# A change to a kernel

A Trainium2 kernel in Tile. Each change is traced through the code before it is run; then its result is given, and at the end why.

## The inputs

From the reference program:

~~~python
D_MODEL = 1024
BATCH = 1
SEQ = 2048
DEPTH = 1
DEC_BATCH = 1
DEC_SEQ = 256
PAST_LEN = 128
D_PLE = 256
CHUNK = 64
N_DIR = 2
EPS = 1e-6
GLA_HEADS = 4
GLA_KEY = D_MODEL // 2
GLA_VAL = D_MODEL
GLA_DK = GLA_KEY // GLA_HEADS
GLA_DV = GLA_VAL // GLA_HEADS
GLA_RANK = 16
GLA_TAU = 16.0
SSD_WIDTH = D_MODEL
SSD_HEADDIM = 64
SSD_HEADS = SSD_WIDTH // SSD_HEADDIM
SSD_GROUPS = 4
SSD_HPG = SSD_HEADS // SSD_GROUPS
SSD_STATE = 128
SSD_CONV = 5
SSD_XBC = SSD_WIDTH + 2 * SSD_GROUPS * SSD_STATE
MIX_WIDTH = GLA_VAL + SSD_WIDTH
SPLIT_SIZES = (GLA_KEY, GLA_KEY, GLA_VAL, GLA_VAL, N_DIR * GLA_RANK,
               SSD_WIDTH, SSD_XBC, N_DIR * SSD_HEADS)
IN_WIDTH = (2 * GLA_KEY + 2 * GLA_VAL + N_DIR * GLA_RANK
            + SSD_WIDTH + SSD_XBC + N_DIR * SSD_HEADS)
kernel_name = "hybrid_gla_ssd_parallel_encoder"
_drawn_inputs = setup_inputs
def setup_inputs(seed: int = 0) -> dict:
    key = jax.random.key(seed)
    ks = jax.random.split(key, 24)
    nrm = jax.random.normal
    f32 = jnp.float32
    dt0 = jnp.exp(jax.random.uniform(ks[12], (DEPTH, N_DIR, SSD_HEADS), f32,
                                     float(np.log(1e-3)), float(np.log(1e-1))))
    return {
        "x_prompt": nrm(ks[0], (BATCH, SEQ, D_MODEL), f32),
        "x_sample": nrm(ks[1], (DEC_BATCH, DEC_SEQ, D_MODEL), f32),
        "p_prompt": nrm(ks[2], (DEPTH, BATCH, SEQ, D_PLE), f32),
        "p_sample": nrm(ks[3], (DEPTH, DEC_BATCH, DEC_SEQ, D_PLE), f32),
        "norm_g": 1.0 + 0.02 * nrm(ks[4], (DEPTH, D_MODEL), f32),
        "w_in": nrm(ks[5], (DEPTH, D_MODEL, IN_WIDTH), f32) * D_MODEL ** -0.5,
        "w_gla_gate": nrm(ks[6], (DEPTH, N_DIR, GLA_RANK, GLA_KEY), f32) * GLA_RANK ** -0.5,
        "b_gla_gate": 0.1 * nrm(ks[7], (DEPTH, N_DIR, GLA_KEY), f32),
        "gla_onorm_g": 1.0 + 0.02 * nrm(ks[8], (DEPTH, GLA_DV), f32),
        "conv_w": nrm(ks[9], (DEPTH, SSD_CONV, SSD_XBC), f32) * SSD_CONV ** -0.5,
        "conv_b": 0.02 * nrm(ks[10], (DEPTH, SSD_XBC), f32),
        "dt_bias": dt0 + jnp.log(-jnp.expm1(-dt0)),
        "a_log": jnp.log(jax.random.uniform(ks[11], (DEPTH, N_DIR, SSD_HEADS), f32, 1.0, 16.0)),
        "d_skip": 1.0 + 0.1 * nrm(ks[13], (DEPTH, SSD_HEADS), f32),
        "ssd_norm_g": 1.0 + 0.02 * nrm(ks[14], (DEPTH, SSD_WIDTH), f32),
        "w_out": nrm(ks[15], (DEPTH, MIX_WIDTH, D_MODEL), f32) * MIX_WIDTH ** -0.5,
        "w_ple_gate": nrm(ks[16], (DEPTH, D_MODEL, D_MODEL), f32) * D_MODEL ** -0.5,
        "w_ple_proj": nrm(ks[17], (DEPTH, D_PLE, D_MODEL), f32) * D_PLE ** -0.5,
        "ple_norm_g": 1.0 + 0.02 * nrm(ks[18], (DEPTH, D_MODEL), f32),
        "final_norm_g": 1.0 + 0.02 * nrm(ks[19], (D_MODEL,), f32),
    }
def setup_inputs(seed=0):
    import zlib
    import numpy as np
    out = dict(_drawn_inputs(seed))
    spreads = {}
    factors = {'norm_g': 2.942,
     'b_gla_gate': 4.23,
     'gla_onorm_g': 23.759,
     'conv_b': 20.976,
     'ssd_norm_g': 42.888,
     'ple_norm_g': 200.0,
     'final_norm_g': 22.763,
     'd_skip': 63.655}
    for name, (base, spread) in spreads.items():
        noise = np.random.default_rng([zlib.crc32(name.encode()), seed]).standard_normal(out[name].shape)
        drawn = base * np.exp(spread * noise) if base else spread * noise
        out[name] = __import__('jax').numpy.asarray(drawn.astype(out[name].dtype))
    for name, factor in factors.items():
        out[name] = (out[name] * factor).astype(out[name].dtype)
    return out
~~~

## The kernel

This version passes the check below. Parts that the changes do not touch are left out, as marked.

~~~python
import math
from contextlib import ExitStack
import concourse.bass as bass
import concourse.tile as tile
from concourse import mybir
from concourse._compat import with_exitstack
F32 = mybir.dt.float32
F32R = mybir.dt.float32r
AF = mybir.ActivationFunctionType
ALU = mybir.AluOpType
PSUM = bass.MemoryType.PSUM
DRAM = bass.MemoryType.DRAM
P = 128
T = 256
C = 128
NBP, NBS = 8, 1
NB = NBP + NBS
NT = NB * T
KT = 8
NH = 4
EPS = 1e-6
TAU = 16.0
QS = 128 ** -0.5
CLAMP = -70.0 * TAU
@with_exitstack
def hybrid(ctx, tc, xT, pT, wsec, wsmall, wlast, wproj, wgate, bgate, norm_g, gla_g,
           conv_w, conv_b, dt_bias, a_log, d_skip, ssd_g, ple_g, fin_g, out):
    nc = tc.nc
    ve, sc, po, te, sy = nc.vector, nc.scalar, nc.gpsimd, nc.tensor, nc.sync
    const = ctx.enter_context(tc.tile_pool(name="const", bufs=1))
    dram = ctx.enter_context(tc.tile_pool(name="scratch", bufs=1, space=DRAM))
    wpool = ctx.enter_context(tc.tile_pool(name="wpool", bufs=1))
    upool = ctx.enter_context(tc.tile_pool(name="upool", bufs=1))
    pp = ctx.enter_context(tc.tile_pool(name="pp", bufs=1, space=PSUM))
    def bank(tag, shape, name):
        return pp.tile(shape, F32, name=name, tag=tag, bufs=3 if tag == "pj" else 5)
    uD = [dram.tile([P, KT, T], F32, name=f"uD{b}") for b in range(NB)]
    cumD = [dram.tile([P, NH, 2, T], F32, name=f"cumD{b}") for b in range(NB)]
    fbD = [dram.tile([32, T], F32, name=f"fbD{b}") for b in range(NB)]
    ebD = [dram.tile([32, T], F32, name=f"ebD{b}") for b in range(NB)]
    mixD = [[dram.tile([P, 2, T], F32, name=f"mixD{b}_{s}") for s in range(8)] for b in range(NB)]
    ssD = [[dram.tile([1, T], F32, name=f"ssD{b}_{s}") for s in range(8)] for b in range(NB)]
    zD = [dram.tile([P, 2, T], F32, name=f"zD{b}") for b in range(NB)]
    UD = [[dram.tile([P, 2, T], F32, name=f"UD{b}_{q}") for q in range(2)] for b in range(NB)]
    hD = [dram.tile([P, KT, T], F32, name=f"hD{b}") for b in range(NB)]
    h1D = [dram.tile([P, KT, T], F32, name=f"h1D{b}") for b in range(NB)]
    ident = const.tile([P, P], F32, name="ident")
    po.memset(ident, 0.0)
    po.affine_select(out=ident, in_=ident, compare_op=ALU.not_equal, fill=1.0, base=0,
                     pattern=[[-1, P]], channel_multiplier=1)
    ones = const.tile([P, P], F32, name="ones")
    ve.memset(ones, 1.0)
    mask = const.tile([P, 2, C], F32, name="mask")
    po.memset(mask, 0.0)
    po.affine_select(out=mask[:, 0, :], in_=mask[:, 0, :], compare_op=ALU.is_gt, fill=1.0, base=0,
                     pattern=[[-1, C]], channel_multiplier=1)
    po.affine_select(out=mask[:, 1, :], in_=mask[:, 1, :], compare_op=ALU.is_ge, fill=1.0, base=0,
                     pattern=[[1, C]], channel_multiplier=-1)
    floor = const.tile([P, C], F32, name="floor")
    ve.memset(floor, CLAMP)
    zero32 = const.tile([32, C], F32, name="zero32")
    ve.memset(zero32, 0.0)
    eps = const.tile([P, 1], F32, name="eps")
    ve.memset(eps, EPS)
    eps4 = const.tile([P, 1], F32, name="eps4")
    ve.memset(eps4, 4.0 * EPS)
    def vec(name, src, shape, scale=None):
        t = const.tile(shape, F32, name=name)
        sy.dma_start(t, src)
        if scale is not None:
            ve.tensor_scalar(t, t, scale, None, ALU.mult)
        return t
    g_in = vec("g_in", norm_g, [P, KT])
    g_gla = vec("g_gla", gla_g, [P, 2], 0.5)
    g_ssd = vec("g_ssd", ssd_g, [P, KT])
    g_ple = vec("g_ple", ple_g, [P, KT], 0.5)
    g_fin = vec("g_fin", fin_g, [P, KT])
    cw = vec("cw", conv_w, [P, 16, 5], 0.5)
    cb = vec("cb", conv_b, [P, 16], 0.5)
    bg = vec("bg", bgate, [P, 2, NH])
    dsk = vec("dsk", d_skip, [P, KT])
    dtb = vec("dtb", dt_bias, [32, 1])
    alog = vec("alog", a_log, [32, 1])
    aneg = const.tile([32, 1], F32, name="aneg")
    sc.activation(aneg, alog, AF.Exp)
    ve.tensor_scalar(aneg, aneg, -1.0, None, ALU.mult)
    dirm = const.tile([32, 2], F32, name="dirm")
    po.memset(dirm, 1.0)
# ... lines 89 to 92 left out
    tm = const.tile([P, 2 * NB, 96], F32, name="tm")
    def split(raw, hi, lo, lo_eng):
        sc.activation(hi, raw, AF.Copy)
        lo_eng.tensor_tensor(lo, raw, hi.bitcast(F32), ALU.subtract)
    def walloc(tag, shape, name, bufs, dt):
        return wpool.tile(shape, dt, name=name, tag=tag, bufs=bufs)
    def load_w(src, tag, alloc=None):
        halves = []
        for kh in range(2):
            raw = upool.tile([P, 4, T], F32, name=f"wr_{tag}_{kh}", tag="uraw", bufs=2)
            sy.dma_start(raw, src[kh])
            hi, lo = ((alloc or walloc)(f"w{q}", [P, 4, T], f"w{q}_{tag}_{kh}", 8, F32R) for q in ("h", "l"))
            split(raw, hi, lo, ve)
            halves.append((hi, lo))
        return halves
    def new_u(name):
        return [tuple(upool.tile([P, 4, T], F32R, name=f"{name}_{q}{kh}", tag=f"u{q}", bufs=3)
                      for q in ("h", "l")) for kh in range(2)]
    def load_u(src, name):
        u = new_u(name)
        for kh in range(2):
            raw = upool.tile([P, 4, T], F32, name=f"{name}_r{kh}", tag="uraw", bufs=2)
            sy.dma_start(raw, src[:, 4 * kh:4 * kh + 4, :])
            split(raw, u[kh][0], u[kh][1], po)
        return u
    def mm3(outs, lhs, rhs, nk=KT):
        for k in range(nk):
            (lh, ll), (rh, rl) = lhs(k), rhs(k)
            te.matmul(outs, lhsT=lh, rhs=rh, start=(k == 0), stop=False, skip_group_check=True)
            te.matmul(outs, lhsT=lh, rhs=rl, start=False, stop=False, skip_group_check=True)
            te.matmul(outs, lhsT=ll, rhs=rh, start=False, stop=(k == nk - 1), skip_group_check=True)
    def wcols(w, f):
        return lambda k: tuple(t[:, k % 4, f * P:(f + 1) * P] for t in w[k // 4])
    def wfull(w):
        return lambda k: tuple(t[:, k % 4, :] for t in w[k // 4])
    def ucols(u, c=None):
        if c is None:
            return lambda k: tuple(t[:, k % 4, :] for t in u[k // 4])
        return lambda k: tuple(t[:, k % 4, c * C:(c + 1) * C] for t in u[k // 4])
    def proj_f(w, u, name):
        ps = bank("pj", [P, 2, T], name)
        for f in range(2):
            mm3(ps[:, f, :], wcols(w, f), ucols(u))
        return ps
    def proj_t(w, u, name):
        ps = bank("pj", [P, 2, T], name)
        for c in range(2):
            mm3(ps[:, c, :], ucols(u, c), wfull(w))
        return ps
    def rstd(ss, r, n, e):
        sc.activation(r, ss, AF.Sqrt, bias=e[:, 0:1], scale=1.0 / n)
        ve.reciprocal(r, r)
    def sum_k(sq, s, eng):
        eng.tensor_tensor(sq[:, 0:4, :], sq[:, 0:4, :], sq[:, 4:8, :], ALU.add)
        eng.tensor_tensor(sq[:, 0:2, :], sq[:, 0:2, :], sq[:, 2:4, :], ALU.add)
        eng.tensor_tensor(s, sq[:, 0, :], sq[:, 1, :], ALU.add)
    def seq_edges(b):
        return b in (0, NBP), b in (NBP - 1, NB - 1)
    with ExitStack() as mctx:
        mp = mctx.enter_context(tc.tile_pool(name="mix", bufs=1))
        def tmp(tag, shape, name, bufs, dt=F32):
            return mp.tile(shape, dt, name=name, tag=tag, bufs=bufs)
# ... lines 155 to 168 left out
        def prep(b):
            nm = f"p{b}"
            xs, sums = [], []
            for kh in range(2):
                x = tmp("t4k", [P, 4, T], f"{nm}x{kh}", 4)
                sy.dma_start(x, xT[b][:, 4 * kh:4 * kh + 4, :])
                sq = upool.tile([P, 4, T], F32, name=f"{nm}sq{kh}", tag="uraw", bufs=2)
# ... lines 176 to 187 left out
            for kh in range(2):
                x = xs[kh]
                for k in range(4):
                    ve.scalar_tensor_tensor(x[:, k, :], x[:, k, :], g_in[:, 4 * kh + k:4 * kh + k + 1], r, ALU.mult,
                                            ALU.mult)
                sy.dma_start(uD[b][:, 4 * kh:4 * kh + 4, :], x)
                split(x, u[kh][0], u[kh][1], po)
            return u
        def prep_gates(b, u):
            nm = f"g{b}"
            ps = bank("pj", [64, T], nm + "ps")
            mm3(ps, lambda k: (wsm[0][:, k, :], wsm[1][:, k, :]), ucols(u))
            lr = tmp("t1k", [96, T], nm + "lr", 7, F32R)
            sc.activation(lr[32:64], ps[32:64], AF.Copy)
            sc.activation(lr[64:96], ps[32:64], AF.Copy)
            ve.tensor_tensor(lr[0:32], ps[32:64], lr[32:64].bitcast(F32), ALU.subtract)
            xd = tmp("t1k", [32, T], nm + "xd", 7)
            ve.tensor_scalar(xd, ps[0:32], dtb[:, 0:1], None, ALU.add)
            ed = tmp("t1k", [32, T], nm + "ed", 7)
            sc.activation(ed, xd, AF.Abs)
            sc.activation(ed, ed, AF.Exp, scale=-1.0)
            for hp in range(2):
                e = tmp("t4k", [P, 2, 2, T], f"{nm}e{hp}", 4)
                m = tmp("t4k", [P, 2, 2, T], f"{nm}m{hp}", 4)
                for hh in range(2):
                    h = 2 * hp + hh
                    pg = bank("pm", [P, 2, T], f"{nm}pg{h}")
                    for d in range(2):
                        te.matmul(pg[:, d, :], lhsT=wg[:, d, h * P:(h + 1) * P], rhs=lr, start=True, stop=True)
                        sc.activation(e[:, hh, d, :], pg[:, d, :], AF.Abs, bias=bg[:, d, h:h + 1])
                        ve.tensor_scalar(m[:, hh, d, :], pg[:, d, :], bg[:, d, h:h + 1], 0.0, ALU.add, ALU.min)
                sc.activation(e, e, AF.Exp, scale=-1.0)
                sc.activation(e, e, AF.Ln, bias=1.0)
                if hp == 0:
                    sc.activation(ed, ed, AF.Ln, bias=1.0)
                po.tensor_tensor(m, m, e, ALU.subtract)
                for hh in range(2):
                    for c in range(2):
                        f = m[:, hh, 0, c * C:(c + 1) * C]
                        ve.tensor_tensor_scan(e[:, hh, 0, c * C:(c + 1) * C], f, floor, 0.0, ALU.add, ALU.max)
                        rev = lambda t: bass.AP(t.tensor, t[:, hh, 1, c * C + C - 1:c * C + C].offset,
                                                [list(t.ap[0]), [-1, C]])
                        ve.tensor_tensor_scan(rev(e), rev(m), floor, 0.0, ALU.add, ALU.max)
                sy.dma_start(cumD[b][:, 2 * hp:2 * hp + 2], e)
            st = tmp("t1k", [96, T], nm + "st", 7)
            ve.scalar_tensor_tensor(ed, xd, 0.0, ed, ALU.max, ALU.add)
            ve.tensor_copy(st[32:64], ed)
            ad = tmp("t1k", [32, T], nm + "ad", 7)
            ve.tensor_scalar(ad, ed, aneg[:, 0:1], None, ALU.mult)
            fw = tmp("t1k", [32, T], nm + "fw", 7)
            tl = tmp("t1k", [32, T], nm + "tl", 7)
            for c in range(2):
                cs = slice(c * C, (c + 1) * C)
                ve.tensor_tensor_scan(fw[:, cs], ad[:, cs], zero32, 0.0, ALU.add, ALU.add)
                rev = lambda t: bass.AP(t.tensor, t[:, c * C + C - 1:c * C + C].offset, [list(t.ap[0]), [-1, C]])
                ve.tensor_tensor_scan(rev(tl), rev(ad), zero32, 0.0, ALU.add, ALU.add)
            ve.tensor_scalar(tl, tl, dirm[:, 1:2], None, ALU.mult)
            ve.scalar_tensor_tensor(st[0:32], fw, dirm[:, 0:1], tl, ALU.mult, ALU.add)
            for c in range(2):
                cs = slice(c * C, (c + 1) * C)
                sc.activation(tl[:, cs], st[0:32, cs], AF.Exp, scale=-1.0, bias=fw[:, c * C + C - 1:c * C + C])
            ve.tensor_tensor(st[64:96], tl, ed, ALU.mult)
            ex = tmp("t1k", [32, T], nm + "ex", 7)
            sc.activation(ex, st[0:32], AF.Exp)
            sy.dma_start(fbD[b], st[0:32])
            sy.dma_start(ebD[b], ex)
            pt = bank("pm", [P, 2, 96], nm + "pt")
            for c in range(2):
                te.transpose(pt[:, c, :], st[:, c * C:(c + 1) * C], ident[0:96, 0:96])
            sc.activation(tm[:, 2 * b:2 * b + 2, :], pt, AF.Copy)
        class Sec:
            def __init__(self, i):
                self.i, self.kind, self.h = i, "gs"[i % 2], i // 2
                self.d1 = i % 2
                self.y1, self.U, self.qd, self.ac = {}, {}, {}, {}
                self.S = {0: None, 1: None}
                self.ms = self.h if self.kind == "g" else NH + self.h
        def chunks(d):
            return (0, 1) if d == 0 else (1, 0)
        def fresh(d, b, c):
            first, last = seq_edges(b)
            return (first and c == 0) if d == 0 else (last and c == 1)
        def storage(s, b):
            nm = f"s{s.i}b{b}"
            s.y1[b] = tmp("y1", [P, 2, 2, C], nm + "y1", 10)
            s.U[b] = tmp("U", [P, 2, T], nm + "U", 3)
            s.qd[b] = tmp("qd", [P, T], nm + "qd", 10)
            s.ac[b] = tmp("ac", [P, 2, 4], nm + "ac", 11)
        def new_state(s, d, nm):
            return tmp("S", [P, T], nm, 4)
        def state_step(s, d, b, c, a, U, nm):
            old = None if fresh(d, b, c) else s.S[d]
            S = new_state(s, d, nm)
            if old is None:
                ve.tensor_copy(S, U)
            elif s.kind == "g":
                ve.scalar_tensor_tensor(S, old, a, U, ALU.mult, ALU.add)
            else:
                ve.tensor_tensor(S.rearrange("p (r e) -> p r e", e=64), old.rearrange("p (r e) -> p r e", e=64),
                                 a.unsqueeze(2).to_broadcast([P, 4, 64]), ALU.mult)
                ve.tensor_tensor(S, S, U, ALU.add)
            s.S[d] = S
        def gla_first(s, b, pq, v):
            nm = f"s{s.i}b{b}f"
            d1, d2 = s.d1, 1 - s.d1
            storage(s, b)
            cm = tmp("t2k", [P, 2, T], nm + "cm", 9)
            sy.dma_start(cm, cumD[b][:, s.h])
            E = tmp("t2k", [P, 2, T], nm + "E", 9)
            En = tmp("t2k", [P, 2, T], nm + "En", 9)
            sc.activation(E, cm, AF.Exp, scale=1.0 / TAU)
            sc.activation(En, cm, AF.Exp, scale=-1.0 / TAU)
            q1 = tmp("t1k", [P, T], nm + "q1", 7)
            qt = {d1: q1, d2: s.qd[b]}
            for d in range(2):
                ve.scalar_tensor_tensor(qt[d], pq[:, 0, :], QS, E[:, d, :], ALU.mult, ALU.mult)
            kt = tmp("t2k", [P, 2, T], nm + "kt", 9)
            ve.tensor_tensor(kt, pq[:, 1, :].unsqueeze(1).to_broadcast([P, 2, T]), En, ALU.mult)
            kh = tmp("t2k", [P, 2, T], nm + "kh", 9)
            acol = lambda d, c: E[:, d, c * C + (C - 1) * (1 - d):c * C + (C - 1) * (1 - d) + 1]
            for d in range(2):
                for c in range(2):
                    ve.tensor_scalar(kh[:, d, c * C:(c + 1) * C], kt[:, d, c * C:(c + 1) * C], acol(d, c), None, ALU.mult)
            for c in range(2):
                ve.tensor_copy(s.ac[b][:, c, 0:1], acol(d2, c))
            pa = bank("pm", [P, 2, 2, C], nm + "pa")
            for c in range(2):
                for d in range(2):
                    cs = slice(c * C, (c + 1) * C)
                    te.matmul(pa[:, c, d, :], lhsT=kt[:, d, cs], rhs=qt[d][:, cs], start=True, stop=True,
                              skip_group_check=True)
            am = tmp("t2k", [P, 2, 2, C], nm + "am", 9)
            ve.tensor_tensor(am, pa, mask.unsqueeze(1).to_broadcast([P, 2, 2, C]), ALU.mult)
            att = tmp("t1k", [P, 2, C], nm + "att", 7)
            po.tensor_tensor(att, am[:, :, 0, :], am[:, :, 1, :], ALU.add)
            pt = bank("pm", [P, 2, 2, C], nm + "pt")
            for d in range(2):
                for c in range(2):
                    te.transpose(pt[:, d, c, :], kh[:, d, c * C:(c + 1) * C], ident)
            kT = tmp("t2k", [P, 2, 2, C], nm + "kT", 9)
            sc.activation(kT, pt, AF.Copy)
            py = bank("pm", [P, 2, 2, C], nm + "py")
            for c in chunks(d1):
                cs = slice(c * C, (c + 1) * C)
                pu = bank("pm", [P, 2, T], f"{nm}pu{c}")
                for d in (d1, d2):
                    te.matmul(pu[:, d, :], lhsT=kT[:, d, c, :], rhs=v[:, c, :], start=True, stop=True,
                              skip_group_check=True)
                inter = not fresh(d1, b, c)
                for f in range(2):
                    te.matmul(py[:, c, f, :], lhsT=v[:, c, f * P:(f + 1) * P], rhs=att[:, c, :], start=True,
                              stop=not inter, skip_group_check=True)
                    if inter:
                        te.matmul(py[:, c, f, :], lhsT=s.S[d1][:, f * P:(f + 1) * P], rhs=q1[:, cs], start=False,
                                  stop=True, skip_group_check=True)
                state_step(s, d1, b, c, acol(d1, c), pu[:, d1, :], f"{nm}S{c}")
                sc.activation(s.U[b][:, c, :], pu[:, d2, :], AF.Copy)
            sc.activation(s.y1[b], py, AF.Copy)
            sy.dma_start(UD[b][s.i % 2], s.U[b])
# ... lines 347 to 362 left out
        def ebc(d, g, b, nm):
            t = tmp("t2k", [P, 2, T], nm, 9)
            src = ebD[b]
            for hh in range(2):
                sy.dma_start(t[64 * hh:64 * hh + 64],
                             bass.AP(src.tensor, src.offset + (16 * d + 4 * g + hh) * T, [[0, 64], [2 * T, 2], [1, T]]))
            return t
        def ssd_first(s, b, xc):
# ... lines 371 to 415 left out
            for c in chunks(d1):
# ... lines 417 to 425 left out
                G = tmp("t2k", [P, 4, C], f"{nm}G{c}", 9)
# ... lines 427 to 444 left out
            for f in range(2):
                xv = xc[:, f, :].rearrange("p (c i) -> p c i", c=2)
                D = dsk[:, 2 * g + f:2 * g + f + 1]
# ... lines 448 to 456 left out
        def final(s, b, pz, z_is_ready):
            nm = f"s{s.i}b{b}l"
            d2 = 1 - s.d1
            if z_is_ready:
                zz = pz
            else:
                zz = gate_z(pz, nm)
            U = tmp("U", [P, 2, T], nm + "U", 3)
            sy.dma_start(U, UD[b][s.i % 2])
            allfresh = all(fresh(d2, b, c) for c in range(2))
            pf = None if allfresh else bank("pm", [P, 2, 2, C], nm + "pf")
            for c in chunks(d2):
                cs = slice(c * C, (c + 1) * C)
                if not fresh(d2, b, c):
                    for f in range(2):
                        te.matmul(pf[:, c, f, :], lhsT=s.S[d2][:, f * P:(f + 1) * P], rhs=s.qd[b][:, cs], start=True,
                                  stop=True, skip_group_check=True)
                a = s.ac[b][:, c, 0:1] if s.kind == "g" else s.ac[b][:, c, :]
                state_step(s, d2, b, c, a, U[:, c, :], f"{nm}S{c}")
            o = tmp("t2k", [P, 2, T], nm + "o", 9)
            ov = o.rearrange("p f (c i) -> p c f i", c=2)
            e2 = ebc(d2, s.h, b, nm + "e2") if s.kind == "s" else None
            for c in range(2):
                if fresh(d2, b, c):
                    po.tensor_copy(ov[:, c], s.y1[b][:, c])
                elif s.kind == "g":
                    ve.tensor_tensor(ov[:, c], pf[:, c], s.y1[b][:, c], ALU.add)
                else:
                    ve.tensor_tensor(ov[:, c], pf[:, c], e2.rearrange("p f (c i) -> p c f i", c=2)[:, c], ALU.mult)
                    po.tensor_tensor(ov[:, c], ov[:, c], s.y1[b][:, c], ALU.add)
            w = tmp("t2k", [P, 2, T], nm + "w", 9)
            po.tensor_tensor(w, o, zz, ALU.mult)
            sy.dma_start(mixD[b][s.ms], w)
            sq = tmp("t2k", [P, 2, T], nm + "sq", 9)
            sc.activation(sq, o if s.kind == "g" else w, AF.Square)
            po.tensor_tensor(sq[:, 0, :], sq[:, 0, :], sq[:, 1, :], ALU.add)
            ps = bank("pm", [P, T], nm + "ps")
            te.matmul(ps, lhsT=ones, rhs=sq[:, 0, :], start=True, stop=True)
            row = tmp("t1k", [1, T], nm + "row", 7)
            sc.activation(row, ps[0:1, :], AF.Copy)
            sy.dma_start(ssD[b][s.ms], row)
        def gate_z(pz, nm):
            th = tmp("t2k", [P, 2, T], nm + "th", 9)
            sc.activation(th, pz, AF.Tanh, scale=0.5)
            zz = tmp("t2k", [P, 2, T], nm + "zz", 9)
            ve.scalar_tensor_tensor(zz, th, 1.0, pz, ALU.add, ALU.mult)
            return zz
        prev = None
        xrs = {}
        for i in range(8):
            s = Sec(i)
            order = list(range(NB)) if s.d1 == 0 else list(range(NB - 1, -1, -1))
            wa = load_w(wsec[3 * i], f"a{i}")
            wb = load_w(wsec[3 * i + 1], f"b{i}")
            wz = load_w(wsec[3 * i - 1], f"z{i - 1}") if i else None
            wz7 = load_w(wsec[23], "z7") if i == 7 else None
            late = []
            def conv_ready(b):
                xc = ssd_conv(s, b, xrs[b])
                ssd_first(s, b, xc)
            for n, b in enumerate(order):
                if i == 0:
                    u = prep(b)
                    prep_gates(b, u)
                else:
                    u = load_u(uD[b], f"u{i}_{b}")
                pz = proj_f(wz, u, f"pz{i}_{b}") if i else None
                if pz is not None:
                    pz = gate_z(pz, f"z{i}_{b}")
                if i == 7:
                    p7 = proj_f(wz7, u, f"pz7_{b}")
                    sy.dma_start(zD[b], gate_z(p7, f"z8_{b}"))
                if s.kind == "g":
                    pq = proj_f(wa, u, f"pq{i}_{b}")
                    pv = proj_t(wb, u, f"pv{i}_{b}")
                    v = tmp("t2k", [P, 2, T], f"v{i}_{b}", 9)
                    sc.activation(v, pv, AF.Copy)
                    gla_first(s, b, pq, v)
                else:
                    xr = tmp("xr", [P, 4, T + 4], f"xr{i}_{b}", 3)
                    first, last = seq_edges(b)
                    px = proj_f(wa, u, f"px{i}_{b}")
                    sc.activation(xr[:, 0:2, 2:T + 2], px, AF.Copy)
                    pb = proj_f(wb, u, f"pb{i}_{b}")
                    sc.activation(xr[:, 2:4, 2:T + 2], pb, AF.Copy)
                    xrs[b] = xr
                    if first:
# ... lines 544 to 546 left out
                    if not last:
                        po.tensor_copy(xr[:, :, T + 2:T + 4], xrs[b + 1][:, :, 2:4])
                        po.tensor_copy(xrs[b + 1][:, :, 0:2], xr[:, :, T:T + 2])
                        conv_ready(b + 1)
                    if first:
                        conv_ready(b)
                if prev is not None:
                    final(prev, b, pz, True)
            prev = s
        wo = [load_w(wlast[n], f"oa{n}") for n in range(4)]
        def mix_block(b, half, r, name):
            u = new_u(name)
            for kh in range(2):
                raw = upool.tile([P, 4, T], F32, name=f"{name}_r{kh}", tag="uraw", bufs=2)
                for q in range(2):
                    sy.dma_start(raw[:, 2 * q:2 * q + 2, :], mixD[b][4 * half + 2 * kh + q])
                for k in range(4):
                    kk = 4 * kh + k
                    g = g_gla[:, kk % 2:kk % 2 + 1] if half == 0 else g_ssd[:, kk:kk + 1]
                    rr = r[:, kk // 2, :] if half == 0 else r[:, 0, :]
                    ve.scalar_tensor_tensor(raw[:, k, :], raw[:, k, :], g, rr, ALU.mult, ALU.mult)
                split(raw, u[kh][0], u[kh][1], po)
            return u
        for b in range(NB):
            zz = tmp("t2k", [P, 2, T], f"zz8_{b}", 9)
            sy.dma_start(zz, zD[b])
            final(prev, b, zz, True)
            r = tmp("t4k", [P, 4, T], f"rg{b}", 4)
            for h in range(NH):
                src = ssD[b][h]
                sy.dma_start(r[:, h, :], bass.AP(src.tensor, src.offset, [[0, P], [1, T]]))
            rstd(r, r, 256.0, eps)
            u = mix_block(b, 0, r, f"mg{b}")
            for n in range(4):
                x = tmp("t2k", [P, 2, T], f"x8_{b}_{n}", 9)
                sy.dma_start(x, xT[b][:, 2 * n:2 * n + 2, :])
                ps = proj_f(wo[n], u, f"oa{b}_{n}")
                ve.tensor_tensor(x, ps, x, ALU.add)
                sy.dma_start(h1D[b][:, 2 * n:2 * n + 2, :], x)
    with ExitStack() as lctx:
        lp = lctx.enter_context(tc.tile_pool(name="last", bufs=1))
        def tmp(tag, shape, name, bufs, dt=F32):
            return lp.tile(shape, dt, name=name, tag=tag, bufs=bufs)
        wo = [load_w(wlast[4 + n], f"ob{n}", tmp) for n in range(4)]
        for b in range(NB):
            nm = f"o{b}"
            rs = tmp("t4k", [P, 4, T], nm + "rs", 1)
            for g in range(4):
                src = ssD[b][4 + g]
                sy.dma_start(rs[:, g, :], bass.AP(src.tensor, src.offset, [[0, P], [1, T]]))
            po.tensor_tensor(rs[:, 0:2, :], rs[:, 0:2, :], rs[:, 2:4, :], ALU.add)
            po.tensor_tensor(rs[:, 0, :], rs[:, 0, :], rs[:, 1, :], ALU.add)
            rr = tmp("t1k", [P, 1, T], nm + "rr", 4)
            rstd(rs[:, 0, :], rr[:, 0, :], 1024.0, eps4)
            u = mix_block(b, 1, rr, nm + "ms")
            for n in range(4):
                h = tmp("t2k", [P, 2, T], f"{nm}h{n}", 4)
# ... lines 604 to 607 left out
    with ExitStack() as lctx:
        lp = lctx.enter_context(tc.tile_pool(name="last2", bufs=1))
# ... lines 610 to 665 left out
def _layout(inputs):
    import numpy as np
    a = {n: np.asarray(v) for n, v in inputs.items()}
    def feat_major(m):
        return np.ascontiguousarray(m.reshape(NB, T, -1, P).transpose(0, 3, 2, 1))
    def cols(w):
        k, m = w.shape
        return w.reshape(k // 512, 4, P, m // T, T).transpose(3, 0, 2, 1, 4)
    def pervec(v):
        return np.ascontiguousarray(v.reshape(-1, P).T)
    d = {}
    d["xT"] = feat_major(np.concatenate([a["x_prompt"][0], a["x_sample"][0]], 0))
    d["pT"] = feat_major(np.concatenate([a["p_prompt"][0, 0], a["p_sample"][0, 0]], 0))
    w = a["w_in"][0]
    offs = np.cumsum([0, 512, 512, 1024, 1024, 32, 1024, 2048, 32])
    q, k, v, zg, lr, zs, xbc, dt = [w[:, offs[n]:offs[n + 1]] for n in range(8)]
    secs = []
    for h in range(NH):
        s1, s2 = slice(h * P, (h + 1) * P), slice(h * T, (h + 1) * T)
        secs += [q[:, s1], k[:, s1], v[:, s2], zg[:, s2]]
        secs += [xbc[:, s2], xbc[:, 1024 + h * P:1024 + (h + 1) * P], xbc[:, 1536 + h * P:1536 + (h + 1) * P], zs[:, s2]]
    d["wsec"] = np.ascontiguousarray(cols(np.concatenate(secs, 1)))
    d["wsmall"] = np.ascontiguousarray(np.concatenate([dt, lr], 1).reshape(KT, P, 64).transpose(1, 0, 2))
    wo = a["w_out"][0]
    d["wlast"] = np.ascontiguousarray(np.concatenate([cols(wo[:1024]), cols(wo[1024:]), cols(a["w_ple_gate"][0])], 0))
    d["wproj"] = np.ascontiguousarray(a["w_ple_proj"][0].reshape(2, P, 1024).transpose(1, 0, 2))
    d["wgate"] = np.ascontiguousarray(a["w_gla_gate"][0])
    d["bgate"] = np.ascontiguousarray(a["b_gla_gate"][0].reshape(2, NH, P).transpose(2, 0, 1))
    d["norm_g"] = pervec(a["norm_g"][0])
    d["gla_g"] = pervec(a["gla_onorm_g"][0])
    d["conv_w"] = np.ascontiguousarray(a["conv_w"][0].reshape(5, 16, P).transpose(2, 1, 0))
    d["conv_b"] = pervec(a["conv_b"][0])
    d["dt_bias"] = np.ascontiguousarray(a["dt_bias"][0].reshape(32, 1))
    d["a_log"] = np.ascontiguousarray(a["a_log"][0].reshape(32, 1))
    d["d_skip"] = pervec(np.repeat(a["d_skip"][0], 64))
    d["ssd_g"] = pervec(a["ssd_norm_g"][0])
    d["ple_g"] = pervec(a["ple_norm_g"][0])
    d["fin_g"] = pervec(a["final_norm_g"])
    return d
def _build(shapes):
    import concourse.bacc as _bacc
    nc = _bacc.Bacc("TRN2", target_bir_lowering=False, num_devices=1)
    args = [nc.dram_tensor(n, s, F32, kind="ExternalInput").ap() for n, s in shapes.items()]
    args.append(nc.dram_tensor("out", (NB, P, KT, T), F32, kind="ExternalOutput").ap())
    with tile.TileContext(nc) as tc:
        hybrid(tc, *args)
    return nc
def kernel(**inputs):
    import numpy as np
    from concourse.bass_utils import run_bass_kernel_spmd as _run
    arrays = _layout(inputs)
    nc = _build({n: v.shape for n, v in arrays.items()})
    r = _run(nc, [arrays], core_ids=[0])
    y = np.asarray(r.results[0]["out"]).transpose(0, 3, 2, 1).reshape(NT, 1024)
    return (np.ascontiguousarray(y[:NBP * T])[None], np.ascontiguousarray(y[NBP * T:])[None])
~~~

## The check

Each version is built for the chip and then run in the instruction-level simulator with its race detector on. The run must end, and the outputs must be finite and agree with the reference within bounds. A version can fail by a data race, a semaphore race, a deadlock, NaN or inf, wrong values, a read of memory that it has not written, or a refusal by the build. The simulator fills memory that was never written with NaN and refuses most reads of bytes that still belong to an earlier tile. Tile gives a tile its slot at its first write; tiles of one tag take their slots in the order in which the code first writes them, while other ready work may be reordered; a deadlock over slots is found when the kernel is built.

## Change 1, to the kernel above

~~~diff
--- before.py
+++ after.py
@@ -21,10 +21,10 @@
 EPS = 1e-6
 TAU = 16.0
 QS = 128 ** -0.5
-CLAMP = -70.0 * TAU
+CLAMP = -40.0 * TAU
 @with_exitstack
 def hybrid(ctx, tc, xT, pT, wsec, wsmall, wlast, wproj, wgate, bgate, norm_g, gla_g,
-           conv_w, conv_b, dt_bias, a_log, d_skip, ssd_g, ple_g, fin_g, out):
+           conv_w, conv_b, dt_bias, a_log, d_skip, ssd_g, ple_g, fin_g, levels, out):
     nc = tc.nc
     ve, sc, po, te, sy = nc.vector, nc.scalar, nc.gpsimd, nc.tensor, nc.sync
     const = ctx.enter_context(tc.tile_pool(name="const", bufs=1))
@@ -35,13 +35,14 @@
     def bank(tag, shape, name):
         return pp.tile(shape, F32, name=name, tag=tag, bufs=3 if tag == "pj" else 5)
     uD = [dram.tile([P, KT, T], F32, name=f"uD{b}") for b in range(NB)]
-    cumD = [dram.tile([P, NH, 2, T], F32, name=f"cumD{b}") for b in range(NB)]
+    laD = [dram.tile([NH, P, 2, T], F32, name=f"laD{b}") for b in range(NB)]
     fbD = [dram.tile([32, T], F32, name=f"fbD{b}") for b in range(NB)]
     ebD = [dram.tile([32, T], F32, name=f"ebD{b}") for b in range(NB)]
-    mixD = [[dram.tile([P, 2, T], F32, name=f"mixD{b}_{s}") for s in range(8)] for b in range(NB)]
-    ssD = [[dram.tile([1, T], F32, name=f"ssD{b}_{s}") for s in range(8)] for b in range(NB)]
+    mixD = [dram.tile([8, P, 2, T], F32, name=f"mixD{b}") for b in range(NB)]
+    ssD = [dram.tile([8, 1, T], F32, name=f"ssD{b}") for b in range(NB)]
     zD = [dram.tile([P, 2, T], F32, name=f"zD{b}") for b in range(NB)]
     UD = [[dram.tile([P, 2, T], F32, name=f"UD{b}_{q}") for q in range(2)] for b in range(NB)]
+    SbD = [dram.tile([2, P, T], F32, name=f"SbD{b}") for b in range(NB)]
     hD = [dram.tile([P, KT, T], F32, name=f"hD{b}") for b in range(NB)]
     h1D = [dram.tile([P, KT, T], F32, name=f"h1D{b}") for b in range(NB)]
     ident = const.tile([P, P], F32, name="ident")
@@ -58,8 +59,10 @@
                      pattern=[[1, C]], channel_multiplier=-1)
     floor = const.tile([P, C], F32, name="floor")
     ve.memset(floor, CLAMP)
-    zero32 = const.tile([32, C], F32, name="zero32")
-    ve.memset(zero32, 0.0)
+    zero = const.tile([P, C], F32, name="zero")
+    ve.memset(zero, 0.0)
+    fmin = const.tile([P, 2], F32, name="fmin")
+    ve.memset(fmin, 0.0)
     eps = const.tile([P, 1], F32, name="eps")
     ve.memset(eps, EPS)
     eps4 = const.tile([P, 1], F32, name="eps4")
@@ -221,14 +224,7 @@
                 if hp == 0:
                     sc.activation(ed, ed, AF.Ln, bias=1.0)
                 po.tensor_tensor(m, m, e, ALU.subtract)
-                for hh in range(2):
-                    for c in range(2):
-                        f = m[:, hh, 0, c * C:(c + 1) * C]
-                        ve.tensor_tensor_scan(e[:, hh, 0, c * C:(c + 1) * C], f, floor, 0.0, ALU.add, ALU.max)
-                        rev = lambda t: bass.AP(t.tensor, t[:, hh, 1, c * C + C - 1:c * C + C].offset,
-                                                [list(t.ap[0]), [-1, C]])
-                        ve.tensor_tensor_scan(rev(e), rev(m), floor, 0.0, ALU.add, ALU.max)
-                sy.dma_start(cumD[b][:, 2 * hp:2 * hp + 2], e)
+                sy.dma_start(laD[b][2 * hp:2 * hp + 2].rearrange("h p d t -> p h d t"), m)
             st = tmp("t1k", [96, T], nm + "st", 7)
             ve.scalar_tensor_tensor(ed, xd, 0.0, ed, ALU.max, ALU.add)
             ve.tensor_copy(st[32:64], ed)
@@ -238,9 +234,9 @@
             tl = tmp("t1k", [32, T], nm + "tl", 7)
             for c in range(2):
                 cs = slice(c * C, (c + 1) * C)
-                ve.tensor_tensor_scan(fw[:, cs], ad[:, cs], zero32, 0.0, ALU.add, ALU.add)
+                ve.tensor_tensor_scan(fw[:, cs], ad[:, cs], zero[0:32], 0.0, ALU.add, ALU.add)
                 rev = lambda t: bass.AP(t.tensor, t[:, c * C + C - 1:c * C + C].offset, [list(t.ap[0]), [-1, C]])
-                ve.tensor_tensor_scan(rev(tl), rev(ad), zero32, 0.0, ALU.add, ALU.add)
+                ve.tensor_tensor_scan(rev(tl), rev(ad), zero[0:32], 0.0, ALU.add, ALU.add)
             ve.tensor_scalar(tl, tl, dirm[:, 1:2], None, ALU.mult)
             ve.scalar_tensor_tensor(st[0:32], fw, dirm[:, 0:1], tl, ALU.mult, ALU.add)
             for c in range(2):
@@ -287,12 +283,22 @@
                                  a.unsqueeze(2).to_broadcast([P, 4, 64]), ALU.mult)
                 ve.tensor_tensor(S, S, U, ALU.add)
             s.S[d] = S
+        def chunk_sums(cm, la, bound, op):
+            for c in range(2):
+                cs = slice(c * C, (c + 1) * C)
+                ve.tensor_tensor_scan(cm[:, 0, cs], la[:, 0, cs], bound, 0.0, ALU.add, op)
+                rev = lambda t: bass.AP(t.tensor, t[:, 1, c * C + C - 1:c * C + C].offset, [list(t.ap[0]), [-1, C]])
+                ve.tensor_tensor_scan(rev(cm), rev(la), bound, 0.0, ALU.add, op)
         def gla_first(s, b, pq, v):
             nm = f"s{s.i}b{b}f"
             d1, d2 = s.d1, 1 - s.d1
             storage(s, b)
+            la = tmp("t2k", [P, 2, T], nm + "la", 9)
+            sy.dma_start(la, laD[b][s.h])
             cm = tmp("t2k", [P, 2, T], nm + "cm", 9)
-            sy.dma_start(cm, cumD[b][:, s.h])
+            chunk_sums(cm, la, floor, ALU.max)
+            ve.tensor_tensor(fmin, fmin, cm[:, 0, C - 1::C], ALU.min)
+            ve.tensor_tensor(fmin, fmin, cm[:, 1, 0::C], ALU.min)
             E = tmp("t2k", [P, 2, T], nm + "E", 9)
             En = tmp("t2k", [P, 2, T], nm + "En", 9)
             sc.activation(E, cm, AF.Exp, scale=1.0 / TAU)
@@ -484,17 +490,19 @@
                 else:
                     ve.tensor_tensor(ov[:, c], pf[:, c], e2.rearrange("p f (c i) -> p c f i", c=2)[:, c], ALU.mult)
                     po.tensor_tensor(ov[:, c], ov[:, c], s.y1[b][:, c], ALU.add)
+            emit(nm, s.kind, b, s.ms, o, zz)
+        def emit(nm, kind, b, ms, o, zz):
             w = tmp("t2k", [P, 2, T], nm + "w", 9)
             po.tensor_tensor(w, o, zz, ALU.mult)
-            sy.dma_start(mixD[b][s.ms], w)
+            sy.dma_start(mixD[b][ms], w)
             sq = tmp("t2k", [P, 2, T], nm + "sq", 9)
-            sc.activation(sq, o if s.kind == "g" else w, AF.Square)
+            sc.activation(sq, o if kind == "g" else w, AF.Square)
             po.tensor_tensor(sq[:, 0, :], sq[:, 0, :], sq[:, 1, :], ALU.add)
             ps = bank("pm", [P, T], nm + "ps")
             te.matmul(ps, lhsT=ones, rhs=sq[:, 0, :], start=True, stop=True)
             row = tmp("t1k", [1, T], nm + "row", 7)
             sc.activation(row, ps[0:1, :], AF.Copy)
-            sy.dma_start(ssD[b][s.ms], row)
+            sy.dma_start(ssD[b][ms], row)
         def gate_z(pz, nm):
             th = tmp("t2k", [P, 2, T], nm + "th", 9)
             sc.activation(th, pz, AF.Tanh, scale=0.5)
@@ -553,7 +561,6 @@
                 if prev is not None:
                     final(prev, b, pz, True)
             prev = s
-        wo = [load_w(wlast[n], f"oa{n}") for n in range(4)]
         def mix_block(b, half, r, name):
             u = new_u(name)
             for kh in range(2):
@@ -567,6 +574,151 @@
                     ve.scalar_tensor_tensor(raw[:, k, :], raw[:, k, :], g, rr, ALU.mult, ALU.mult)
                 split(raw, u[kh][0], u[kh][1], po)
             return u
+        def exact_att(nm, att, q, k, cm, cs, lv):
+            pa = bank("pm", [P, C], nm + "pd")
+            te.matmul(pa, lhsT=k[:, cs], rhs=q[:, cs], start=True, stop=True)
+            ve.tensor_tensor(att, pa, ident, ALU.mult)
+            B = C // 2
+            for l in range(7):
+                n = C // (2 * B)
+                ex = tmp("t1k", [P, 2, C], f"{nm}ex{l}", 7)
+                qe, ke = (ex[:, j].rearrange("p (n h b) -> p n h b", h=2, b=B) for j in range(2))
+                cf, cb_ = (cm[:, d, cs].rearrange("p (n h b) -> p n h b", h=2, b=B) for d in range(2))
+                rf = cf[:, :, 0, B - 1:B].to_broadcast([P, n, B])
+                rb = cb_[:, :, 1, 0:1].to_broadcast([P, n, B])
+                ve.tensor_tensor(qe[:, :, 1, :], cf[:, :, 1, :], rf, ALU.subtract)
+                ve.tensor_tensor(qe[:, :, 0, :], cb_[:, :, 0, :], rb, ALU.subtract)
+                ve.tensor_tensor(ke[:, :, 0, :], rf, cf[:, :, 0, :], ALU.subtract)
+                ve.tensor_tensor(ke[:, :, 1, :], rb, cb_[:, :, 1, :], ALU.subtract)
+                sc.activation(ex, ex, AF.Exp, scale=1.0 / TAU)
+                ve.tensor_tensor(ex[:, 0], ex[:, 0], q[:, cs], ALU.mult)
+                ve.tensor_tensor(ex[:, 1], ex[:, 1], k[:, cs], ALU.mult)
+                pa = bank("pm", [P, C], f"{nm}pa{l}")
+                te.matmul(pa, lhsT=ex[:, 1], rhs=ex[:, 0], start=True, stop=True)
+                am = tmp("t1k", [P, C], f"{nm}am{l}", 7)
+                ve.tensor_tensor(am, pa, lv[:, l, :], ALU.mult)
+                ve.tensor_tensor(att, att, am, ALU.add)
+                B //= 2
+        def gla_exact(h):
+            nm = "x"
+            w = {}
+            for n, key in enumerate(("qk", "v", "z")):
+                w[key] = []
+                for kh in range(2):
+                    t = walloc("wh", [P, 4, T], f"{nm}w{key}{kh}", 8, F32)
+                    sy.dma_start(t, wsec[6 * h + n, kh])
+                    w[key].append(t)
+            lv = tmp("t4k", [P, 7, C], nm + "lv", 4)
+            sy.dma_start(lv, levels)
+            def load(b, tag):
+                u = [upool.tile([P, 4, T], F32, name=f"{nm}{tag}{b}{kh}", tag="u" + "hl"[kh], bufs=3) for kh in range(2)]
+                for kh in range(2):
+                    sy.dma_start(u[kh], uD[b][:, 4 * kh:4 * kh + 4, :])
+                return u
+            def px_f(dst, key, f, u):
+                for k in range(KT):
+                    te.matmul(dst, lhsT=w[key][k // 4][:, k % 4, f * P:(f + 1) * P], rhs=u[k // 4][:, k % 4, :],
+                              start=(k == 0), stop=(k == KT - 1), skip_group_check=True)
+            def kv(b, u, tag):
+                ps = bank("pj", [P, 2, T], f"{nm}{tag}pk{b}")
+                px_f(ps[:, 1, :], "qk", 1, u)
+                pv = bank("pj", [P, 2, T], f"{nm}{tag}pv{b}")
+                for c in range(2):
+                    for k in range(KT):
+                        te.matmul(pv[:, c, :], lhsT=u[k // 4][:, k % 4, c * C:(c + 1) * C],
+                                  rhs=w["v"][k // 4][:, k % 4, :], start=(k == 0), stop=(k == KT - 1),
+                                  skip_group_check=True)
+                v = tmp("t2k", [P, 2, T], f"{nm}{tag}v{b}", 9)
+                sc.activation(v, pv, AF.Copy)
+                return ps, v
+            def decays(b, tag):
+                la = tmp("t2k", [P, 2, T], f"{nm}{tag}la{b}", 9)
+                sy.dma_start(la, laD[b][h])
+                cm = tmp("t2k", [P, 2, T], f"{nm}{tag}cm{b}", 9)
+                chunk_sums(cm, la, zero, ALU.min)
+                return cm
+            def update(b, c, d, cm, k, v, S, tag):
+                n = f"{nm}{tag}{b}{c}"
+                e = c * C + (C - 1) * (1 - d)
+                tot = tmp("ac", [P, 2], n + "tot", 11)
+                ve.tensor_scalar(tot[:, 0:1], cm[:, d, e:e + 1], 1.0 / TAU, None, ALU.mult)
+                sc.activation(tot[:, 1:2], tot[:, 0:1], AF.Exp)
+                kh = tmp("t1k", [P, C], n + "kh", 7)
+                sc.activation(kh, cm[:, d, c * C:(c + 1) * C], AF.Exp, scale=-1.0 / TAU, bias=tot[:, 0:1])
+                ve.tensor_tensor(kh, kh, k[:, c * C:(c + 1) * C], ALU.mult)
+                pt = bank("pm", [P, C], n + "pt")
+                te.transpose(pt, kh, ident)
+                kT = tmp("t1k", [P, C], n + "kT", 7)
+                sc.activation(kT, pt, AF.Copy)
+                pu = bank("pm", [P, T], n + "pu")
+                te.matmul(pu, lhsT=kT, rhs=v[:, c, :], start=True, stop=True)
+                S2 = tmp("S", [P, T], n + "S", 4)
+                ve.scalar_tensor_tensor(S2, S, tot[:, 1:2], pu, ALU.mult, ALU.add)
+                return S2
+            def state0(n):
+                S = tmp("S", [P, T], n, 4)
+                ve.memset(S, 0.0)
+                return S
+            for b in range(NB - 1, -1, -1):
+                u = load(b, "a")
+                pk, v = kv(b, u, "a")
+                k = tmp("t1k", [P, T], f"{nm}ak{b}", 7)
+                sc.activation(k, pk[:, 1, :], AF.Copy)
+                cm = decays(b, "a")
+                for c in (1, 0):
+                    if fresh(1, b, c):
+                        S = state0(f"{nm}aS0{b}")
+                    sy.dma_start(SbD[b][c], S)
+                    S = update(b, c, 1, cm, k, v, S, "a")
+            for b in range(NB):
+                u = load(b, "b")
+                pq, v = kv(b, u, "b")
+                px_f(pq[:, 0, :], "qk", 0, u)
+                pz = bank("pj", [P, 2, T], f"{nm}pz{b}")
+                for f in range(2):
+                    px_f(pz[:, f, :], "z", f, u)
+                zz = gate_z(pz, f"{nm}z{b}")
+                qk = tmp("t2k", [P, 2, T], f"{nm}qk{b}", 9)
+                sc.activation(qk[:, 0, :], pq[:, 0, :], AF.Copy, scale=QS)
+                sc.activation(qk[:, 1, :], pq[:, 1, :], AF.Copy)
+                q, k = qk[:, 0, :], qk[:, 1, :]
+                cm = decays(b, "b")
+                qt = tmp("t2k", [P, 2, T], f"{nm}qt{b}", 9)
+                sc.activation(qt, cm, AF.Exp, scale=1.0 / TAU)
+                ve.tensor_tensor(qt, qt, q.unsqueeze(1).to_broadcast([P, 2, T]), ALU.mult)
+                o = tmp("t2k", [P, 2, T], f"{nm}o{b}", 9)
+                for c in range(2):
+                    cs = slice(c * C, (c + 1) * C)
+                    if fresh(0, b, c):
+                        S = state0(f"{nm}bS0{b}")
+                    Sb = tmp("U", [P, T], f"{nm}Sb{b}{c}", 3)
+                    sy.dma_start(Sb, SbD[b][c])
+                    att = tmp("t1k", [P, C], f"{nm}att{b}{c}", 7)
+                    exact_att(f"{nm}{b}{c}", att, q, k, cm, cs, lv)
+                    py = bank("pm", [P, 2, C], f"{nm}py{b}{c}")
+                    for f in range(2):
+                        fs = slice(f * P, (f + 1) * P)
+                        te.matmul(py[:, f, :], lhsT=v[:, c, fs], rhs=att, start=True, stop=False, skip_group_check=True)
+                        te.matmul(py[:, f, :], lhsT=S[:, fs], rhs=qt[:, 0, cs], start=False, stop=False,
+                                  skip_group_check=True)
+                        te.matmul(py[:, f, :], lhsT=Sb[:, fs], rhs=qt[:, 1, cs], start=False, stop=True,
+                                  skip_group_check=True)
+                    sc.activation(o[:, :, cs], py, AF.Copy)
+                    S = update(b, c, 0, cm, k, v, S, "b")
+                emit(f"{nm}e{b}", "g", b, h, o, zz)
+        ind = const.tile([P, 2], F32, name="ind")
+        ve.tensor_scalar(ind, fmin, 0.999 * CLAMP, None, ALU.is_le)
+        pn = bank("pm", [1, 2], "pn")
+        te.matmul(pn, lhsT=ones[:, 0:1], rhs=ind, start=True, stop=True)
+        cnt = const.tile([1, 2], F32, name="cnt")
+        ve.tensor_copy(cnt, pn)
+        ve.tensor_tensor(cnt[:, 0:1], cnt[:, 0:1], cnt[:, 1:2], ALU.add)
+        flag = const.tile([1, 1], mybir.dt.int32, name="flag")
+        ve.tensor_copy(flag, cnt[:, 0:1])
+        with tc.If(nc.values_load(flag[0:1, 0:1], min_val=0, max_val=2 * P) > 0):
+            with tc.For_i(0, NH, 1) as h:
+                gla_exact(h)
+        wo = [load_w(wlast[n], f"oa{n}") for n in range(4)]
         for b in range(NB):
             zz = tmp("t2k", [P, 2, T], f"zz8_{b}", 9)
             sy.dma_start(zz, zD[b])
@@ -701,6 +853,9 @@
     d["ssd_g"] = pervec(a["ssd_norm_g"][0])
     d["ple_g"] = pervec(a["ple_norm_g"][0])
     d["fin_g"] = pervec(a["final_norm_g"])
+    i = np.arange(C)
+    lv = [(i[:, None] // (2 * n) == i // (2 * n)) & (i[:, None] // n != i // n) for n in (64, 32, 16, 8, 4, 2, 1)]
+    d["levels"] = np.ascontiguousarray(np.stack(lv, 1).astype(np.float32))
     return d
 def _build(shapes):
     import concourse.bacc as _bacc
~~~

### Trace

1. The hunks in order.
 - `CLAMP` goes from -1120 to -640; `hybrid` gains `levels` before `out`.
 - `cumD` becomes `laD[b]` [4,128,2,256]. `mixD[b]` and `ssD[b]` become single DRAM tiles with a leading 8. `SbD` is new.
 - `zero32` becomes `zero` [128,128]; `fmin` [128,2] is new.
 - `prep_gates` stores `m` and no longer scans; its fw/tl scans read `zero[0:32]`.
 - `chunk_sums` is new. `gla_first` takes one more `t2k` tile and updates `fmin`.
 - The tail of `final` becomes `emit`.
 - `wo` loading moves down. `exact_att` and `gla_exact` use tags wh, t4k, uh, ul, pj, pm, t1k, t2k, ac, S and U.
 - `ind`, `cnt`, `flag`, an `If` and a `For_i` are new; `_layout` adds `levels`.

2. Argument order. Is `levels` bound to the right parameter? `_build` passes the dict in insertion order and then `out`. `d["levels"]` is inserted after `fin_g`, and the signature has `fin_g, levels, out`. Its shape is `np.stack(lv, 1)` = [128,7,128], which fits `lv` [P,7,C]: 3584 bytes in a 4096-byte t4k slot.

3. The store of `m`. `laD[b][2 * hp:2 * hp + 2].rearrange("h p d t -> p h d t")` gives [128,2,2,256], the shape of `m`. The permutation is on the DRAM side, so SBUF keeps partitions in dim 0. `m` is complete after `po.tensor_tensor(m, m, e, ALU.subtract)`. Trips hp=0 and 1 fill heads 0..3. The reader `laD[b][s.h]` is [128,2,256], written in section 0 before `gla_first` of the same b. Each byte read therefore has a writer.

4. The scans. For c=0, direction 0 covers columns 0..127. The reverse starts at `t[:, 1, 127:128].offset` and steps -1 for 128 elements, ending at column 0 of row 1. For c=1 it starts at 255 and ends at 128. All of `cm` is written. The scan is (state + la) max floor, as in the old lines, with `floor` [128,128] against a 128-long input. In `prep_gates`, `zero[0:32]` has the old shape and starts at partition 0, as `ad` does, so the two-input quadrant condition holds.

5. `fmin`. `cm[:, 0, C - 1::C]` names columns 127 and 255, shape [128,2]; `cm[:, 1, 0::C]` names 0 and 128. These are the chunk totals of each direction, all written by step 4. `ve.memset(fmin, 0.0)` precedes every read. The updates are in place on VectorE; Tile orders them, since `fmin` is a tracked tile.

6. Does the new clamp alter values? u is normalised times about 2.94, so the gate logits have standard deviation near 3 with a bias near 0.42. The log-sigmoid then averages about -1.4, so a 128-token chunk sums to about -180 with a spread of tens. That is far from -640, so the max never bites and `E` and `En` hold what they held before. Should it bite, `En` is at most exp(40) ≈ 2.4e17, which is finite in fp32.

7. t2k slots in `gla_first` (9). First writes run th, zz, v, la, cm, E, En, kt, kh, am, kT, then e2, o, w, sq of `final`. `la` frees after the scans, `cm` after both exps and the `fmin` updates, `En` after kt. Held longest are zz, v and E. No holder waits on a later tile, so nothing closes a cycle.

8. `emit` and the merged DRAM tiles. `final` calls `emit(nm, s.kind, b, s.ms, o, zz)`; the closure name is bound before the first call at i=1. `ssD[b][h]` is now an indexed view, and the readers use `src.tensor, src.offset`, so the offset h*256 travels with it. `mixD[b][4 * half + 2 * kh + q]` reaches the same eight slices as before.

9. The flag. `ind` is 1 where `fmin` <= -639.36. `lhsT=ones[:, 0:1]`, `rhs=ind` gives [1,2] in a pm bank, is copied to `cnt`, added, and converted to int32; the maximum 256 equals `2 * P`. Every byte is written before its read. By step 6 the value is 0, so the branch is not taken. The body must still build.

10. Slots inside the body. Live across the branch are section 7's y1 (9 of 10), qd (9 of 10) and ac (9 of 11), read by the later `final`. `update` takes `ac` for `tot`: two free slots, each released after the `S2` write. Would allocation insist on a fixed rotation? Section i frees these tiles in the reverse of the order it stored them, with two spares, which works only with a free pool, so the two suffice. wh: six halves of 8, after section 7's weights are dead and before `wo`, which now follows. t2k, pass b: v, zz, qk, cm, qt, o, then w and sq, with th and la transient: eight. t1k: att, ex, am, kh, kT within 7. pj: pq, pv, pz, exactly 3, each freed by its evacuation. S: old and new of 4. uh and ul: one each of 3. No cycle appears.

11. PSUM in the body. `kv` finishes `ps[:, 1, :]` before `px_f(pq[:, 0, :], ...)` starts with start=True in the same bank. The PSUM page of the Trainium skill says such a start clears the bank's bits and not its data, and the finished group accumulates no more. `py` runs f=0 to its stop before f=1 starts. Each VectorE instruction has at most one PSUM tensor: `pa` with `ident`, `pa` with `lv`, `pu` with `S`, `pz` with `th`. GpSimd's operands in `emit` are SBUF tiles.

12. `exact_att`. At l=0, B=64 and n=1; at l=3, B=8 and n=8; at l=6, B=1 and n=64. `qe` and `ke` each get both halves, so `ex` is full before the Exp. Forward, (cf_i - rf) + (rf - cf_j) is the needed difference with both terms at most 0; backward with `rb` is likewise. `lv` selects pairs that split at that level, and `pa*ident` counts the diagonal once, as the two masks of the passing code do (j<=i and i<j).

13. State and dynamic index. In pass a, b=8, c=1 is fresh and so is b=7, c=1, so `S` is always bound before `SbD[b][c]` is stored; all 18 slices are written before pass b loads them. Pass b is fresh at b=0 and b=8, c=0. The runtime h appears only in DRAM views: `wsec[6 * h + n, kh]`, `laD[b][h]`, `mixD[b][ms]`, `ssD[b][ms]`. Column block 6h is q and k, 6h+1 is v, 6h+2 is the gate, matching `secs`.

14. Space. Printed tags: wpool 65536, upool 32768, mix 95776, together 194080 bytes per partition; const is about 10.6 KiB. `zero` replaces a tile that reserved the same 512 bytes on all partitions. The growth is `fmin`, `ind`, `cnt` and `flag`, about 128 bytes with padding. `wsm` and `wg` are allocated in left-out lines, so the total cannot be formed; a tight margin is a residual doubt.

15. Weighing. The taken path changes where the sums are formed, not their values. The riskiest new access is the branch reading `flag` and skipping a body that shares slots with section 7's live tiles; the free slots of step 10 and `ve.tensor_copy(flag, cnt[:, 0:1])` close it. Residual doubts are a build refusal in the runtime-indexed body, the strided slice, or a few bytes of space. The forecast is a pass.

Verdict before the run: it passes the check (chance of passing: 80 in 100).

### Result

The version deadlocked.

~~~text
DeadlockException: Deadlock detected!
Tile wr_oa1_0_26699 (needed by I-26700, InstDMACopy from kernel.py::106) is waiting for a slot of tag 'uraw' of pool 'upool' (bufs=2); all of that tag's slots are held by wr_oa0_0_26687, wr_oa0_1_26693.
Tile xa81tot_23168 (needed by I-23097, BassTileConditionalBlock from kernel.py::718) is waiting for a slot of tag 'ac' of pool 'mix' (bufs=11); only 9 of that tag's slots are held (by s7b0ac_22905, s7b1ac_22758, s7b2ac_22363, s7b3ac_21969, s7b4ac_21575, s7b5ac_21181, s7b6ac_20787, s7b7ac_20398, s7b8ac_19767), but this control-flow block can't start until as many are free as its body uses.
If the tiles on a line above must be live at the same time, raise bufs= for their tag or give some of them another tag.
  line 872, in kernel: nc = _build({n: v.shape for n, v in arrays.items()})
  line 865, in _build: with tile.TileContext(nc) as tc:
~~~

## Trying a fix

The second message line is the root. The conditional block writes a tile `tot` of tag `ac`. Of 11 slots, 9 are held by section 7's `s.ac[b]`, stored for b=0..8 and read by the `final(prev, b, zz, True)` calls after the block. The block starts only when as many slots are free as its body uses. Its body uses 36 `tot` tiles, more than the 2 free slots, so it waits for tiles that only code behind it releases. The `uraw` line, 2 of 2 held by oa0's raws, follows: their splits write `wh` tiles queued behind the body's. The line at fault is `tot = tmp("ac", ...)`. The repair needs a tag without holders across the block; `t1k` has none and adds no space. `y1` and `qd`, also held, are not used in the body.

~~~diff
--- before.py
+++ after.py
@@ -641,5 +641,5 @@
                 n = f"{nm}{tag}{b}{c}"
                 e = c * C + (C - 1) * (1 - d)
-                tot = tmp("ac", [P, 2], n + "tot", 11)
+                tot = tmp("t1k", [P, 2], n + "tot", 7)
                 ve.tensor_scalar(tot[:, 0:1], cm[:, d, e:e + 1], 1.0 / TAU, None, ALU.mult)
                 sc.activation(tot[:, 1:2], tot[:, 0:1], AF.Exp)
~~~

No body tag is then held by a tile read after the block. In `update`, pass a holds `k`, `tot`, `kh` and `kT`, and pass b holds `att` in place of `k`: four of 7 `t1k` slots, each released without a later tile of that tag. An 8-byte tile fits a 1024-byte slot, so space stays equal. What remains is a fault hidden behind the deadlock, in the runtime-indexed body or the space total; a pass is likelier. Chance of passing: 80 in 100.

The patched version passed the check.

The pass confirms that `tot` in tag `ac` was what stopped the build; it was not run on a chip. The patch cures the fault for the check and keeps all of the change. It gives up a slot of `t1k`, shared with `kh` and `kT`. The forecast's "each released without a later tile of that tag" is false: `S2` reads `tot` and needs `pu`, which needs `kT`, a later `t1k` tile. The four fit in 7. More slots for `ac` would be another place, untested.

## Why change 1 failed

The message states the deciding rule: a control-flow block cannot start until as many slots of a tag are free as its body uses. The value of `flag` cannot help, since a deadlock over slots is found when the kernel is built, before any branch is taken. Before the change no conditional block is printed after section 7, and `storage` makes the only printed allocation of tag `ac`, so its nine live tiles stood in the way of nothing.

On a chip. The build stops while the instructions are being ordered, so no program exists and nothing reaches a chip.

The trace in hindsight. Step 10 went wrong. It reached the right tag and counts, "ac (9 of 11)" and "two free slots, each released after the `S2` write", then concluded "the two suffice". It treated the body as straight-line code whose tiles recycle one at a time. It tested only rotation against a free pool, and never asked how a conditional block obtains slots.

Step 7's "No holder waits on a later tile" is false as well, though it did not stop this build. `la` is read by the scans that write `cm`, `E` by the instructions that write `kh`, and `zz` by the one that writes `w`, each a later `t2k` tile. The nine slots have to hold such tiles together.

The printed code showed the danger: tiles of a body tag live across `tc.If`, freed only by the `final` loop below it. That the block shares slots with them was known to step 15, which called it the riskiest access, yet cited "the free slots of step 10" as closing it.

Its residual doubts, a build refusal, the strided slice and space, were not what failed, and the patched version passed with all three as they stood.

To carry over. When a change adds a `tc.If` or loop body, list each pool tag the body uses, and check whether tiles of that tag are live across the block and freed only after it. The block needs all the slots its body is charged for free before it starts, so recycling inside the body does not make a few spare slots enough.
